# A change to a kernel

A Trainium2 kernel in raw Bass. Each change is traced through the code before it is run; then its result is given, and at the end why.

## The inputs

From the reference program:

~~~python
D_MODEL = 1024
BATCH = 1
SEQ = 1024
DEPTH = 1
MEM_LEN = 256
N_MLSTM_HEADS = 4
MLSTM_HEAD_DIM = 128
MLSTM_WIDTH = N_MLSTM_HEADS * MLSTM_HEAD_DIM
CONV_WIDTH = 4
MLSTM_CHUNK = 128
N_DIFF_HEADS = 4
DIFF_QK_DIM = 64
DIFF_V_DIM = 2 * DIFF_QK_DIM
DIFF_WIDTH = N_DIFF_HEADS * DIFF_V_DIM
Q_BLOCK = 128
N_MEM_HEADS = 4
MEM_HEAD_DIM = 128
MEM_WIDTH = N_MEM_HEADS * MEM_HEAD_DIM
MIX_WIDTH = MLSTM_WIDTH + DIFF_WIDTH + MEM_WIDTH
IN_WIDTHS = (MLSTM_WIDTH, MLSTM_WIDTH, MLSTM_WIDTH,
             2 * N_DIFF_HEADS * DIFF_QK_DIM, 2 * N_DIFF_HEADS * DIFF_QK_DIM, DIFF_WIDTH, DIFF_WIDTH,
             MEM_WIDTH, MEM_WIDTH)
IN_WIDTH = 4608
NORM_EPS = 1e-6
_first_inputs = first_inputs
_narrow_inputs = first_inputs
CHUNK = 64
LEFT_CHUNKS = 8
BAND = (LEFT_CHUNKS + 1) * CHUNK
ATT_HEADS = 8
ATT_HEAD_DIM = 64
ATT_WIDTH = ATT_HEADS * ATT_HEAD_DIM
MAX_REL_DIST = 128
SGU_CHUNK = 128
SGU_GROUPS = 4
SGU_WIDTH = 512
SGU_GROUP_DIM = SGU_WIDTH // SGU_GROUPS
def setup_inputs(seed=0):
    out = dict(first_inputs(seed))
    for name, value in second_inputs(seed + 1).items():
        if name != "x":
            out[name + "_2"] = value
    for name, value in third_inputs(seed + 2).items():
        if name != "x":
            out[name + "_3"] = value
    return out
def setup_inputs(seed=0):
    import zlib
    import numpy as np
    out = dict(_drawn_inputs(seed))
    spreads = {}
    factors = {}
    for name, (base, spread) in spreads.items():
        noise = np.random.default_rng([zlib.crc32(name.encode()), seed]).standard_normal(out[name].shape)
        drawn = base * np.exp(spread * noise) if base else spread * noise
        out[name] = __import__('jax').numpy.asarray(drawn.astype(out[name].dtype))
    for name, factor in factors.items():
        out[name] = (out[name] * factor).astype(out[name].dtype)
    return out
~~~

## The kernel

This version passes the check below. Parts that the changes do not touch are left out, as marked.

~~~python
import math
from contextlib import ExitStack
import concourse.bass as bass
from concourse import mybir
from concourse.alu_op_type import AluOpType as ALU
F32 = mybir.dt.float32
F32R = mybir.dt.float32r
ACT = mybir.ActivationFunctionType
AX = mybir.AxisListType.X
P = 128
D = 1024
KB = D // P
T = 1024
NT = T // P
HALF = 512
BANK = 512
QUAD = 4 * BANK
TILES = 16
# ... lines 19 to 36 left out
def plan(blocks):
    tiles, where = [], {}
    slot = quad = 0
# ... lines 40 to 46 left out
    def feature(name, w, col, outs, ks=range(KB)):
        add(name, [(w, k, col + o) for o in range(outs) for k in ks], outs // 2)
    def token(name, w, col, outs, quads=2):
# ... lines 50 to 89 left out
    at = 0
# ... lines 91 to 108 left out
    def wait(self, n=None):
# ... lines 110 to 117 left out
def build(nc, xT, memT, stream, params, wqkv, sgu, bias2, lru_w, metaT, outT, o_scr, h_scr, blocks=(1, 2, 3)):
    TL, WH = plan(blocks)
    NSLOT = len(TL) // TILES
    with ExitStack() as ctx:
# ... lines 122 to 133 left out
        def L(name, n):
            return S(name), LATER[name][1] + n
# ... lines 136 to 145 left out
        def at(name, offset, shape, dt=F32):
            return nc.alloc_sbuf_tensor_at(name, shape, dt, offset=base + offset)
        ps = ctx.enter_context(nc.psum_tensor("ps", [P, 8 * BANK], F32))
        RAW = at("raw", 0, [P, 2, TILES, P])
        WHI = at("whi", 16384, [P, 2, TILES, P], F32R)
        WLO = at("wlo", 32768, [P, 2, TILES, P], F32R)
        X = 49152
        XHI = at("xhi", X, [P, KB, T], F32R)
        XLO = at("xlo", X + 32768, [P, KB, T], F32R)
        C = X + 66560
        PAR = at("par", C, [P, NPARAM])
        A = C + 8512
# ... lines 158 to 163 left out
        def par(name, j=0, n=1, rows=slice(0, P)):
            return PAR[rows, PARAMS[name][0] + j:PARAMS[name][0] + j + n]
# ... lines 166 to 168 left out
        EPSC = par("eps")
# ... lines 170 to 172 left out
        def free(quad):
            return S(f"quad_free{quad % 2}")
        def freed(quad, ob, loop=None):
# ... lines 176 to 179 left out
        def weights_high(act, n):
            s, r = SHARED[n], SHARED[n] % 2
            act.wait_ge(raw_loaded[r], 16 * (s // 2 + 1))
            act.wait_ge(slot_used, s - 1)
            for t in (slice(0, TILES // 2), slice(TILES // 2, TILES)):
                nc.scalar.activation(WHI[:, r, t], RAW[:, r, t], ACT.Copy).then_inc(S("hi_by_act"), 1)
        quad_ready, split_done, slot_used, hi_done = S("quad_ready"), S("split_done"), S("slot_used"), S("hi_done")
        raw_loaded = [S("raw_loaded0"), S("raw_loaded1")]
        norm_counts = dict(sq=0, add=0, sum=0, root=0, recip=0, diag=0, inv=0, x=0, hi=0, lo=0, kept=0)
        def norm_set(name, src, n, gain, scr, before, nb=KB, hi=None, lo=None, out=None, bank=0, spread_at=None,
                     tiles=None, weight=None):
            N = dict(bank=QUAD * ((before + 1) % 2) + BANK * bank, src=src, n=n, gain=gain, nb=nb, hi=hi, lo=lo, out=out, before=dict(norm_counts),
                     weight=weight, eps=None)
# ... lines 193 to 204 left out
        def of(N, step, n):
            return S("norm_" + step), N["before"][step] + n
        def norm_square(act, N, b):
            if b >= 3:
                act.wait_ge(*of(N, "add", b - 2))
            dst = N["acc"][:, :] if b == 0 else N["sq"][:, b % 2, :]
            scale = N["weight"](b) if N["weight"] else 1.0
            nc.scalar.activation(dst, N["src"](b), ACT.Square, scale=scale).then_inc(S("norm_sq"), 1)
        def norm_add(dve, N, b):
            if b == 0:
                return
            dve.wait_ge(*of(N, "sq", b + 1))
            if b >= 2:
                dve.wait_ge(*of(N, "add", b - 1))
            nc.vector.tensor_tensor(N["acc"][:, :], N["acc"][:, :], N["sq"][:, b % 2, :], ALU.add)\
# ... lines 220 to 225 left out
        def norm_columns(pe, N):
            pe.wait_ge(*of(N, "add", N["nb"] - 1))
            for j, w in norm_tiles(N):
                mm = nc.tensor.matmul(ps[0:w, N["bank"] + j:N["bank"] + j + 1], N["acc"][:, P * j:P * j + w],
                                      par("ones", 0, 1), start=True, stop=True)
            mm.then_inc(S("norm_sum"), 1)
        def norm_spread(pe, N):
            pe.wait_ge(*of(N, "diag", 1))
            for c in range(0, N["n"], HALF):
                w, rows = min(HALF, N["n"] - c), min(P, N["n"])
                mm = nc.tensor.matmul(ps[:, N["bank"] + c:N["bank"] + c + w], ONES[0:rows, :], N["diag"][0:rows, c:c + w],
                                      start=True, stop=True)
            mm.then_inc(S("norm_inv"), 1)
        def norm_root(act, N):
            act.wait_ge(*of(N, "sum", 1))
            tiles, rows = len(norm_tiles(N)), min(P, N["n"])
            nc.scalar.activation(NCOL[0:rows, 0:tiles], ps[0:rows, N["bank"]:N["bank"] + tiles], ACT.Sqrt, bias=(N["eps"] or EPSC)[0:rows, :],
                                 scale=1.0 / (N["nb"] * P)).then_inc(S("norm_root"), 1)
        def raw_high(act, N, b):
            nc.scalar.activation(N["hi"](b), N["src"](b), ACT.Copy, scale=N["gain"](b)).then_inc(S("norm_hi"), 1)
        def raw_low(dve, N, b):
            dve.wait_ge(*of(N, "hi", b + 1))
            nc.vector.scalar_tensor_tensor(N["lo"](b), N["src"](b), N["gain"](b), N["hi"](b).bitcast(F32),
                                           ALU.mult, ALU.subtract).then_inc(S("norm_lo"), 1)
        def norm_keep(act, N):
            act.wait_ge(*of(N, "inv", 1))
            nc.scalar.activation(N["kept"][:, :], ps[:, N["bank"]:N["bank"] + N["n"]], ACT.Copy).then_inc(S("norm_kept"), 1)
        def norm_diag(dve, N):
            tiles, rows = len(norm_tiles(N)), min(P, N["n"])
            dve.wait_ge(*of(N, "root", 1))
            nc.vector.reciprocal(NCOL[0:rows, 0:tiles], NCOL[0:rows, 0:tiles]).then_inc(S("norm_recip"), 1)
            dve.wait_ge(*of(N, "recip", 1))
            nc.vector.tensor_tensor(N["diag"][0:rows, :].rearrange("p (j t) -> p j t", j=tiles),
                                    IDENT[0:rows, 0:rows].unsqueeze(1).to_broadcast([rows, tiles, rows]),
                                    NCOL[0:rows, 0:tiles].unsqueeze(2).to_broadcast([rows, tiles, rows]), ALU.mult)\
                .then_inc(S("norm_diag"), 1)
        def norm_inv(dve, N, made=False):
            if not made:
                norm_diag(dve, N)
            dve.wait_ge(*of(N, "inv", 1))
            return ps[:, N["bank"]:N["bank"] + N["n"]]
        def norm_apply(dve, N, following=None, made=False):
            inv = norm_inv(dve, N, made)
            for b in range(N["nb"] + 1):
                if b < N["nb"]:
                    dst = N["out"](b) if N["out"] else N["sq"][:, b % 2, :]
                    if not N["out"] and b >= 2:
                        dve.wait_ge(*of(N, "lo", b - 1))
# ... lines 274 to 277 left out
                if b >= 1 and not N["out"]:
                    dve.wait_ge(*of(N, "hi", b))
                    nc.vector.tensor_tensor(N["lo"](b - 1), N["sq"][:, (b - 1) % 2, :], N["hi"](b - 1).bitcast(F32),
                                            ALU.subtract).then_inc(S("norm_lo"), 1)
        def norm_again(dve, N, first, end):
            for b in range(first, end):
                if b >= 2:
                    dve.wait_ge(*of(N, "lo", KB + b - 1))
# ... lines 286 to 289 left out
        def norm_low_again(dve, N, b):
            dve.wait_ge(*of(N, "hi", KB + b + 1))
            nc.vector.tensor_tensor(N["lo"](b), N["again"][:, b % 2, :], N["hi"](b).bitcast(F32), ALU.subtract)\
                .then_inc(S("norm_lo"), 1)
        def norm_hi_again(act, N, last_raw):
            act.wait_ge(quad_ready, last_raw + 1)
            for b in range(KB):
                act.wait_ge(*of(N, "x", b + 1))
                nc.scalar.activation(N["hi"](b), N["again"][:, b % 2, :], ACT.Copy).then_inc(S("norm_hi"), 1)
        def norm_hi(act, N):
            for b in range(N["nb"]):
                act.wait_ge(*of(N, "x", b + 1))
                nc.scalar.activation(N["hi"](b), N["sq"][:, b % 2, :], ACT.Copy).then_inc(S("norm_hi"), 1)
        early_step = (S("early"), 1)
        def slot_start(pe, slot, loop):
            pe.wait_ge(split_done, up(slot + 1, loop))
        def quad_start(pe, quad, loop=None):
            n = 2 * (quad // 2)
# ... lines 308 to 324 stand in the diff
                        slot_start(pe, s, sloop)
                    if ready and o == 0:
                        pe.wait_ge(*ready(n))
                    w_hi, w_lo = WHI[:, r, t % TILES, :], WLO[:, r, t % TILES, :]
                    for m, (w, x) in enumerate(((w_hi, xhi), (w_hi, xlo), (w_lo, xhi))):
                        for a, width, c in chunks:
                            mm = nc.tensor.matmul(ps[:, c0 + c:c0 + c + width], w, x(k, a, width),
                                                  start=(n == 0 and m == 0), stop=(n == len(ks) - 1 and m == 2))
                            if first and (s > 0 or sloop is not None) and not (given_back and t == 0):
                                mm.then_inc(slot_used, 1)
# ... lines 335 to 341 stand in the diff
                    mm.then_inc(*early_step)
        def down_tiles(pe, where, n, ready, sloop, qloop, early=False):
            slot, quad = where
            order = [(o, k) for o in range(4) for k in range(n - 1)] + [(o, n - 1) for o in range(4)]
            order += [(o, k) for o in range(4, 8) for k in range(n)]
            for o, k in order:
                q = quad + o // 2
                if k == 0 and o % 2 == 0:
                    quad_start(pe, q, qloop)
                c0 = QUAD * (q % 2) + 2 * BANK * (o % 2)
                t = o * n + k
                s, r = slot + t // TILES, (slot + t // TILES) % 2
                first = t % TILES == 0
                if first:
                    slot_start(pe, s, sloop)
                if o == 0:
                    pe.wait_ge(*ready(k))
                w_hi, w_lo = WHI[:, r, t % TILES, :], WLO[:, r, t % TILES, :]
                for m, (w, x) in enumerate(((w_hi, hhi), (w_hi, hlo), (w_lo, hhi))):
                    for a, c in ((0, 0), (HALF, BANK)):
                        mm = nc.tensor.matmul(ps[:, c0 + c:c0 + c + HALF], w, x(k, a, HALF),
                                              start=(k == 0 and m == 0), stop=(k == n - 1 and m == 2))
                        if first:
                            mm.then_inc(slot_used, 1)
                        first = False
                if k == n - 1 and o % 2 == 1:
                    mm.then_inc(quad_ready, 1)
                elif early and k == n - 1 and o == KB - 2:
                    mm.then_inc(*early_step)
        def token_tiles(pe, where, xhi, xlo, nt=NT, tiles=None, given_back=(0, 1)):
            slot, quad = where
            for i in range(2):
                s = slot + i
                r = s % 2
                slot_start(pe, s, None)
                first = s > 0 and i in given_back
                for tt in tiles or range(nt):
                    q = quad + tt // 4
# ... lines 380 to 382 left out
                    for kk in range(4):
                        k = 4 * i + kk
                        w_hi = WHI[:, r, 4 * kk:4 * kk + 4, :].rearrange("p a b -> p (a b)")
                        w_lo = WLO[:, r, 4 * kk:4 * kk + 4, :].rearrange("p a b -> p (a b)")
                        for m, (x, w) in enumerate(((xhi, w_hi), (xhi, w_lo), (xlo, w_hi))):
                            mm = nc.tensor.matmul(ps[:, c:c + BANK], x(k, P * tt, P), w, start=(k == 0 and m == 0),
                                                  stop=(k == KB - 1 and m == 2))
                            if first:
                                mm.then_inc(slot_used, 1)
                            first = False
                    if i == 1 and (tt % 4 == 3 or tt == nt - 1):
                        mm.then_inc(quad_ready, 1)
        xhi = lambda k, a, w: XHI[:, k, a:a + w]
        xlo = lambda k, a, w: XLO[:, k, a:a + w]
        if 1 in blocks:
            XS = at("x_in", A, [P, KB, T])
# ... lines 399 to 420 left out
        def _(pool):
            def split(r, loads, done, used):
                pool.wait_ge(raw_loaded[r], loads)
                if used is not None:
                    pool.wait_ge(slot_used, used)
                for piece in range(PIECES_W):
                    t = slice(TILES // PIECES_W * piece, TILES // PIECES_W * (piece + 1))
                    if piece == 0:
                        one = par("ones", 0, P).unsqueeze(1).to_broadcast([P, TILES // PIECES_W, P])
                        nc.gpsimd.tensor_tensor(WHI[:, r, t], RAW[:, r, t], one, ALU.mult).then_inc(hi_done, 1)
                    else:
                        nc.gpsimd.tensor_copy(WHI[:, r, t], RAW[:, r, t]).then_inc(hi_done, 1)
# ... lines 433 to 462 left out
        if 1 in blocks:
            NRM1 = norm_set("n1", lambda b: XS[:, b, :], T, lambda b: par("norm_g", b), A + 32768, WH["x_m"][1],
# ... lines 465 to 494 left out
            GD = small("g_d", [P, 4])
            SM = small("soft", [P, 4, 8])
# ... lines 497 to 513 left out
            NRMM = norm_set("nm", lambda b: MS[:, b, :], MEM, lambda b: par("mem_norm_g", b), A + 81920, WH["mem_k"][1],
                            hi=lambda b: MXH[:, b, :], lo=lambda b: MXL[:, b, :])
# ... lines 516 to 526 left out
            HX = at("x_again", X + 16384, [P, KB, T])
            STEPS = [(h, j) for h, order in enumerate((range(NT), (0, 1, 2, 3, 4, 6, 5, 7), (0, 1, 2, 3, 4, 7, 6, 5),
                                                                 (6, 7, 5, 4, 3, 2, 1, 0)))
                     for j in order]
# ... lines 531 to 541 left out
            return 2 * BANK * ((2 * i + m) % 3)
        def cross_scores(j):
            return 2 * BANK * (j % 2)
        def work(n):
            return 2 * BANK + 2 * BANK * (n % 2)
# ... lines 547 to 553 stand in the diff
            quad_start(pe, WH["o_m"][1] + 2)
            for n in range(13):
                if n < 12:
                    h = n % 4
                    kind = n // 4
# ... lines 559 to 584 left out
            token_tiles(pe, WH["o_m"], xhi, xlo, tiles=range(4, NT), given_back=(1,))
            pe.wait_ge(S("rows_a"), 6)
            for c in range(NT):
                for n, row in enumerate((R3, R0, R2)):
# ... lines 589 to 638 left out
            slot, quad = WH["q_d"]
# ... lines 640 to 652 left out
            last = WH["v_d"][1] + 1
# ... lines 654 to 664 left out
            for i in range(n_steps + 3):
                if i < n_steps:
# ... lines 667 to 669 left out
                    for c in range(0, n, HALF):
                        w = min(HALF, n - c)
                        for m in range(2):
# ... lines 673 to 675 left out
                            if i == c == m == 0:
                                mm.then_inc(slot_used, 1)
# ... lines 678 to 708 left out
            feature_tiles(pe, WH["mem_k"], 4, range(KB), mhi, mlo, chunks=mem_chunk, ready=lambda n: of(NRMM, "lo", n + 1),
                          given_back=True, before={(2, 0): lambda: pe.wait_ge(S("d_od"), 2 * H1)})
            token_tiles(pe, WH["mem_v"], mhi, mlo, nt=2)
            feature_tiles(pe, WH["q_c"], 4, range(KB), xhi, xlo)
            last = WH["q_c"][1] + 1
# ... lines 714 to 742 left out
        def act_block1(act):
# ... lines 744 to 831 left out
            def exponentials(i, m):
# ... lines 833 to 837 left out
                nc.scalar.activation(buf[:, 0:n], ps[:, scores_at(i, m):scores_at(i, m) + n], ACT.Exp,
                                     bias=SM[:, i % 4, 2 + m:3 + m], scale=-1.0,
# ... lines 840 to 864 left out
            for g in range(2 * H1):
# ... lines 866 to 873 left out
                nc.scalar.activation(PR[:, 4 + g // 2, HALF * (g % 2):HALF * (g % 2 + 1)], ps[:, c:c + BANK], ACT.Copy,
                                     scale=GD[:, g // 2:g // 2 + 1]).then_inc(S("d_od"), 1)
# ... lines 876 to 931 left out
        def dve_block1(dve):
# ... lines 933 to 1161 left out
            for b in range(KB):
# ... lines 1163 to 1165 left out
                else:
                    dve.wait_ge(quad_ready, q + 1)
# ... lines 1168 to 1183 left out
        def pe_group(pe, k, n, up_where, down_where, blocks_before, loop, N=None, early=False):
            sl = loop and (loop[0], loop[1])
            ql = loop and (loop[0], loop[2])
            outs = 2 * n if k == "f2" else n
            before = N and {(0, 7): lambda: norm_columns(pe, N), (1, 2): lambda: norm_spread(pe, N),
                            (2, 0): lambda: pe.wait_ge(*of(N, "kept", 1))}
            if N and k == "f2":
                before[0, 7] = lambda: (norm_columns(pe, N), meta_columns(pe))
                before[1, 2] = lambda: (norm_spread(pe, N), meta_spread(pe))
                before[3, 0] = lambda: pe.wait_ge(*L("meta_step", 8))
            feature_tiles(pe, up_where, outs, range(KB), xhi, xlo, sloop=sl, qloop=ql, o_per_quad=outs // n,
                          before=before, ready=N and (lambda m: of(N, "lo", m + 1)))
# ... lines 1196 to 1204 left out
        def act_group(act, k, n, up_quad, blocks_before, loop, N=None):
            ql, bl = loop and (loop[0], loop[2]), loop and (loop[0], n)
            for j in range(n):
# ... lines 1208 to 1211 left out
                elif not N:
                    act.wait_ge(quad_ready, up(q + 1, ql))
# ... lines 1214 to 1219 left out
        def relu_raw(dve, N, j, q):
            dve.wait_ge(quad_ready, q + 1)
# ... lines 1222 to 1224 left out
        def dve_group(dve, k, n, up_quad, down_quad, blocks_before, loop, stream_tile, after=None, first=None):
            ql, bl = loop and (loop[0], loop[2]), loop and (loop[0], n)
            for j in range(n):
# ... lines 1228 to 1230 left out
                if k == "f2" and first:
                    dve.wait_ge(quad_ready, q + 1)
# ... lines 1233 to 1250 left out
            for b in range(KB):
# ... lines 1252 to 1256 left out
                if after and b == KB - 2:
                    dve.wait_ge(*L("early", 2 if k == "f2" else 3))
                else:
                    dve.wait_ge(quad_ready, up(q + 1, ql))
# ... lines 1261 to 1272 left out
        def pe_groups(pe, k, N):
            at_group, end, tail, slots, quads = layer(k)
            pe_group(pe, k, 4, *at_group(0), 0, None, N)
            pe.wait_ge(*of(N, "lo", 2 * KB))
            with pe.Fori(1, end) as i:
                pe_group(pe, k, 4, *at_group(0), 0, (i, slots, quads))
            for g, n, blocks_before in tail:
                pe_group(pe, k, n, *at_group(g), blocks_before, None, early=g == tail[-1][0])
        def act_groups(act, k, N):
            at_group, end, tail, slots, quads = layer(k)
            act_group(act, k, 4, at_group(0)[0][1], 0, None, N)
            act.wait_ge(*of(N, "lo", 2 * KB))
# ... lines 1285 to 1297 left out
        if 2 in blocks:
# ... lines 1299 to 1301 left out
            x2_low = lambda b: XLO[:, 4 + b, :] if b < 4 else XLB[:, b - 4, :]
            x2hi, x2lo = (lambda k, a, w: x2_high(k)[:, a:a + w]), (lambda k, a, w: x2_low(k)[:, a:a + w])
            NRM2 = norm_set("n2", lambda b: HX[:, b, :], T, lambda b: GG2[:, b:b + 1], 0, WH["q_2"][1], hi=x2_high, lo=x2_low,
                            tiles=(at("squares_2", X + 49152, [P, 2, T]), at("n2_acc", X + 57344, [P, T])[:, :],
                                   at("n2_diag", A + 8192, [P, T])[:, :]),
                            weight=lambda b: W2[:, b:b + 1])
# ... lines 1308 to 1314 stand in the diff
            BIAS = at("bias_2", A + 49152, [P, HEADS2, SPAN])
            P2 = at("p_2", A + 69632, [P, 4, SPAN])
            PT2 = at("p_t2", A + 79872, [P, 3, SPAN])
            AT = at("att", A, [P, 4, T])
            ATH = at("att_hi", X + 16384, [P, 4, T], F32R)
# ... lines 1320 to 1329 left out
            SGW = at("sgu_w", A + 81920, [P, 1024])
# ... lines 1331 to 1338 left out
            NRMG = norm_set("n2g", lambda b: H2[:, b, :], T, lambda b: par("norm_ffn_2", b), A + 32768, WH["up_2_0"][1],
                            hi=lambda b: XHI[:, b, :], lo=lambda b: XLO[:, b, :], spread_at=A + 81920)
            ahi, alo = (lambda k, a, w: ATH[:, k, a:a + w]), (lambda k, a, w: ATL[:, k, a:a + w])
            shi, slo = (lambda k, a, w: SH[:, k, a:a + w]), (lambda k, a, w: SL[:, k, a:a + w])
            STEPS2 = [(j, h) for j in range(NT) for h in range(HEADS2)]
        def span(j):
            n = min(P * (j + 1), SPAN)
            return P * (j + 1) - n, n, SPAN - n
# ... lines 1347 to 1353 stand in the diff
            last = WH["v_2"][1] + 1
            quad_start(pe, last + 1)
            quad_start(pe, last + 2)
            n_steps, n_pairs = len(STEPS2), len(STEPS2) // 2
            def turn(s):
# ... lines 1359 to 1397 left out
            for pair in range(2):
                feature_tiles(pe, WH[f"gate_0{pair}"], 4, range(KB), x2hi, x2lo)
                feature_tiles(pe, WH[f"branch_0{pair}"], 4, range(4), ahi, alo,
                              ready=(lambda n: (S("att_lo"), n + 1)) if pair == 0 else None)
            token_tiles(pe, WH["vs_2"], x2hi, x2lo)
            feature_tiles(pe, WH["u_2"], 4, range(KB), x2hi, x2lo)
            last = WH["u_2"][1] + 1
# ... lines 1405 to 1414 left out
            for pair in range(2):
                feature_tiles(pe, WH[f"gate_1{pair}"], 4, range(KB), x2hi, x2lo)
                feature_tiles(pe, WH[f"branch_1{pair}"], 4, range(4), shi, slo,
                              ready=(lambda n: (S("sgu_lo_done"), n + 1)) if pair == 0 else None)
            feature_tiles(pe, WH["out_2"], 8, range(KB), ohi, olo, ready=lambda n: (S("mg_lo"), n + 1), last=S("mg_used"))
            pe_groups(pe, "f2", NRMG)
        def act_block2(act):
# ... lines 1422 to 1425 left out
            for b in range(0, KB, 2):
                act.wait_ge(*L("e_x", b + 2))
                act.dma_start(h_blocks[:, b:b + 2, :], HX[:, b:b + 2, :]).then_inc(S("h_spilled"), 16)
            act.wait_ge(S("bias_loaded"), 16)
            nc.scalar.activation(BIAS[:, :, :], BIAS[:, :, :], ACT.Copy, scale=-1.0).then_inc(S("bias_turned"), 1)
            for name, dst, scale in (("q_2", Q2, -(64.0 ** -0.5)), ("k_2", K2, 1.0)):
# ... lines 1432 to 1434 left out
                for b in range(4):
                    q = q0 + b // 2
                    act.wait_ge(quad_ready, q + 1)
                    nc.scalar.activation(dst[:, b, :], half(q, b % 2), ACT.Copy, scale=scale).then_inc(free(q), 1)
            q0 = WH["v_2"][1]
            for s in range(2):
                act.wait_ge(quad_ready, q0 + s + 1)
# ... lines 1442 to 1461 left out
            def gates(branch, pair):
                q0 = WH[f"gate_{branch}{pair}"][1]
                for b in range(4):
                    q = q0 + b // 2
                    act.wait_ge(quad_ready, q + 1)
                    if pair:
                        before = WH[f"branch_{branch}0"][1] + b // 2
                        act.wait_ge(free(before), freed(before, b % 2))
                    nc.scalar.activation(SG[:, b, :], half(q, b % 2), ACT.Sigmoid,
                                         bias=par("b_gate_2", 8 * branch + 4 * pair + b)).then_inc(free(q), 1)
# ... lines 1472 to 1479 left out
            for s in range(2):
                act.wait_ge(quad_ready, q0 + s + 1)
# ... lines 1482 to 1486 left out
            nc.scalar.activation(MV2[:, :, 1], MV2[:, :, 1], ACT.Sqrt, bias=EPSC).then_inc(S("vs_sd"), 1)
            q0 = WH["u_2"][1]
            for b in range(4):
                q = q0 + b // 2
                act.wait_ge(quad_ready, q + 1)
# ... lines 1492 to 1545 left out
        def dve_block2(dve):
# ... lines 1547 to 1577 left out
            def merge(branch, pair, blocks=range(4)):
                for b in blocks:
                    q, o = WH[f"branch_{branch}{pair}"][1] + b // 2, 4 * pair + b
                    gate = WH[f"gate_{branch}{pair}"][1] + b // 2
                    dve.wait_ge(quad_ready, q + 1)
# ... lines 1583 to 1612 left out
            for g in range(4):
# ... lines 1614 to 1617 left out
                bias = SGW[:, HALF + P * g:HALF + P * (g + 1)].unsqueeze(1).to_broadcast([P, NT, P])
# ... lines 1619 to 1646 left out
            for b in range(KB):
                q = WH["out_2"][1] + b // 2
                dve.wait_ge(quad_ready, q + 1)
# ... lines 1650 to 1665 left out
            dve.wait_ge(*of(NRMG, "kept", 1))
# ... lines 1667 to 1672 left out
            def after(b):
                norm_add(dve, NRM3, b)
                final_add(dve, LAST, b)
# ... lines 1676 to 1680 left out
        if 3 in blocks:
# ... lines 1682 to 1688 left out
            W3 = small("square_weights_3", [P, KB])
# ... lines 1690 to 1692 left out
            FCOL = small("final_columns", [P, KB])
            weight_step, meta_step = (S("weight_step"), 1), (S("meta_step"), 1)
            XH3 = at("xhi3", X, [P, KB, LW], F32R)
            XL3 = at("xlo3", X + 33280, [P, KB, LW], F32R)
            FIRST3 = WH[PAIRS3[0][0]][1]
            SCR3 = at("scratch_3", X, [P, KB, LW])
# ... lines 1699 to 1710 stand in the diff
                pe.wait_ge(*L("meta_step", 1))
                for b in range(KB):
                    mm = nc.tensor.matmul(ps[0:META, META_AT:META_AT + 1], MSQ[:, b, :], par("ones", 0, 1),
                                          start=(b == 0), stop=(b == KB - 1))
                mm.then_inc(*meta_step)
# ... lines 1716 to 1719 left out
            def final_square(act, F, b):
                wait_later(act, F["names"][1], b - F["ahead"])
                dst = F["acc"] if b == 0 else F["sq"](b)
                nc.scalar.activation(dst, F["src"](b), ACT.Square).then_inc(S(F["names"][0]), 1)
            def final_add(dve, F, b):
                if b == 0:
                    return
                dve.wait_ge(*L(F["names"][0], b + 1))
                wait_later(dve, F["names"][1], b - 1)
                nc.vector.tensor_tensor(F["acc"], F["acc"], F["sq"](b), ALU.add).then_inc(S(F["names"][1]), 1)
# ... lines 1730 to 1736 stand in the diff
                pe.wait_ge(*L(F["names"][2], 4))
                for a in range(0, T, HALF):
                    mm = nc.tensor.matmul(ps[:, F["at"] + a:F["at"] + a + HALF], ONES, F["diag"][:, a:a + HALF],
                                          start=True, stop=True)
                mm.then_inc(S(F["names"][2]), 1)
            def double_high(act, N, F):
                for b in range(KB):
                    act.wait_ge(*of(N, "x", b + 1))
# ... lines 1745 to 1751 stand in the diff
                for b in range(KB + 1):
                    if b < KB:
                        if b >= 2:
                            dve.wait_ge(*of(N, "lo", b - 1))
                        nc.vector.scalar_tensor_tensor(N["again"][:, b % 2, :], N["src"](b), N["gain"](b), inv, ALU.mult, ALU.mult)\
                            .then_inc(S("norm_x"), 1)
                    if b >= 1:
                        dve.wait_ge(*of(N, "hi", b))
                        nc.vector.tensor_tensor(N["lo"](b - 1), N["again"][:, (b - 1) % 2, :], N["hi"](b - 1).bitcast(F32),
                                                ALU.subtract).then_inc(S("norm_lo"), 1)
                    if b == 2:
                        dve.wait_ge(*L(F["names"][2], 2))
                        nc.vector.reciprocal(FCOL[:, :], FCOL[:, :]).then_inc(S(F["names"][2]), 1)
                        dve.wait_ge(*L(F["names"][2], 3))
                        nc.vector.tensor_tensor(F["diag"].rearrange("p (j t) -> p j t", j=NT),
                                                IDENT.unsqueeze(1).to_broadcast([P, NT, P]),
                                                FCOL[:, :].unsqueeze(2).to_broadcast([P, NT, P]), ALU.mult)\
                            .then_inc(S(F["names"][2]), 1)
                dve.wait_ge(*L(F["names"][2], 5))
                for b in order:
                    nc.vector.scalar_tensor_tensor(F["src"](b), F["src"](b), F["gain"](b), ps[:, F["at"]:F["at"] + T],
                                                   ALU.mult, ALU.mult).then_inc(S(F["names"][3]), 1)
            x3hi, x3lo = (lambda k, a, w: XH3[:, k, a:a + w]), (lambda k, a, w: XL3[:, k, a:a + w])
# ... lines 1775 to 1782 left out
            TI = at("l_i", A + 70784, [P, LW])
            TU = at("l_u", A + 74944, [P, LW])
# ... lines 1785 to 1794 left out
            THIRDS = ((0, 348), (348, 346), (694, 346))
# ... lines 1796 to 1800 left out
            NRMP = norm_set("n3p", lambda b: H3[:, b, :], T, lambda b: par("norm_mlp_g_3", b), A + 54336, WH["up_3_0"][1],
                            hi=lambda b: XHI[:, b, :], lo=lambda b: XLO[:, b, :], bank=2, spread_at=A + 81920)
# ... lines 1803 to 1806 left out
            QUAD3 = {("l" if k == "g" and i >= 12 else k, b): FIRST3 + i for i, (k, b) in enumerate(TRIOS)}
            LRU_SUM, CC_SUM = (0, 1, 2, 4), (3, 5, 6, 7)
            MINE, OTHER = QUAD * (WH["out_3b"][1] % 2), QUAD * ((WH["out_3b"][1] + 1) % 2)
            PIECES = [(g, a, w) for a, w in ((0, HALF), (HALF, HALF), (T, META)) for g in range(2)]
        def trio(q, a=0, w=T):
            c = 3 * BANK * (q % 2)
            return ps[:, c + a:c + a + w]
# ... lines 1814 to 1820 stand in the diff
                pe.wait_ge(free(q), 2 * (q // 2))
            c0 = 3 * BANK * (q % 2)
            if o == 0:
# ... lines 1824 to 1833 stand in the diff
                        mm = nc.tensor.matmul(ps[:, c0 + BANK * i:c0 + BANK * i + width], w, x(k, a, width),
                                              start=(k == 0 and m == 0), stop=(k == KB - 1 and m == 2))
# ... lines 1836 to 1841 stand in the diff
                n = len(PIECES) * b + i
                wait(pe, S("l_gate"), n - 1)
                c = BANK * (6 + n % 2)
                nc.tensor.matmul(ps[:, c:c + w], LRUW[:, g, b, :], TX[:, piece_cols(a, w)], start=True, stop=True)\
                    .then_inc(S("l_piece"), 1)
        def pe_block3(pe):
# ... lines 1848 to 1855 stand in the diff
            pe_gates(pe, 0)
            pe_out(pe, "vg_1", 0)
            pe_out(pe, "vg_1", 1)
            pe_out(pe, "x_2", 0)
            pe_gates(pe, 1)
            pe_out(pe, "x_2", 1)
            pe_out(pe, "vg_2", 0)
            pe_out(pe, "vg_2", 1)
            pe_gates(pe, 2)
            pe_out(pe, "vg_3", 0)
            pe_out(pe, "vg_3", 1)
            pe_out(pe, "g_0", 0)
            pe_gates(pe, 3)
            pe_out(pe, "g_0", 1)
            pe_out(pe, "g_2", 0)
            pe_out(pe, "g_2", 1)
            last = QUAD3["l", 3]
            for q in (last - 1, last):
                pe.wait_ge(free(q), 2 * (q // 2) + 2)
            pe.wait_ge(S("l_gate"), 4 * len(PIECES))
            def row_sums(s, c, b, *more):
                pe.wait_ge(*L("m_sq", s + 1))
                for a in range(0, T, HALF):
                    for row, x in ((0, SQ3[:, s % 2, :]),) + more:
                        mm = nc.tensor.matmul(ps[row:row + 1, c + a:c + a + HALF], par("ones", 0, 1), x[:, a:a + HALF],
# ... lines 1881 to 1885 left out
            def columns(row, c):
# ... lines 1887 to 1890 left out
            def spread(diag, c):
                for a in range(0, T, HALF):
                    mm = nc.tensor.matmul(ps[:, c + a:c + a + HALF], ONES, diag[:, a:a + HALF], start=True, stop=True)
# ... lines 1894 to 1899 left out
            columns(0, OTHER).then_inc(S("l_cols"), 1)
# ... lines 1901 to 1903 left out
            slot = WH["out_3a"][0]
            def lru_half(o, between=None):
                c0 = MINE + 2 * BANK * (o % 2)
                wait_later(pe, "lh_kept", o - 1)
                for k in range(4):
# ... lines 1909 to 1917 left out
                    w_hi, w_lo = WHI[:, r, t % TILES, :], WLO[:, r, t % TILES, :]
                    for m, (w, x) in enumerate(((w_hi, xhi), (w_hi, xlo), (w_lo, xhi))):
                        for a in (0, HALF):
                            mm = nc.tensor.matmul(ps[:, c0 + a:c0 + a + HALF], w, x(k, a, HALF),
                                                  start=(k == 0 and m == 0), stop=False)
                            if first:
                                mm.then_inc(slot_used, 1)
# ... lines 1925 to 1930 left out
            def cc_columns():
                pe.wait_ge(*L("cc_rows", 1))
                columns(32, OTHER)
                columns(0, OTHER + BANK).then_inc(S("cc_cols"), 1)
# ... lines 1935 to 1952 left out
            def rms_columns():
                pe.wait_ge(*L("cc_rroot", 1))
                columns(0, OTHER + 2 * BANK).then_inc(S("r_cols"), 1)
# ... lines 1956 to 1958 left out
            feature_tiles(pe, WH["out_3b"], 8, range(4, 8), xhi, xlo, ready=lambda n: L("cc_lo", n + 1), last=S("cc_used"),
                          before={(1, 0): rms_sums, (1, 2): rms_columns, (2, 0): rms_spread, (3, 0): lambda: pe.wait_ge(*L("cc_inv_kept", 1))})
            pe_groups(pe, "f3", NRMP)
            norm_sum(pe, NRME)
        def act_block3(act):
# ... lines 1964 to 1978 left out
            def keep(kind, b, dst, pad, func):
                q = QUAD3[kind, b]
                act.wait_ge(quad_ready, q + 1)
# ... lines 1982 to 1998 left out
            def long_first(b):
                act.wait_ge(S("c_gated"), b + 1)
                nc.scalar.activation(CCO[:, b, :], CC[:, b, META:META + T], ACT.Identity, bias=par("cc_conv_b_3", b),
                                     scale=par("cc_conv_w_3", b)).then_inc(S("cc_first"), 1)
            def short_first(b):
# ... lines 2004 to 2006 left out
                nc.scalar.activation(TX[:, :], XL_[:, b, 0:LW], ACT.Identity, bias=par("lru_conv_b_3", b),
                                     scale=par("lru_conv_w_3", b)).then_inc(S("l_first"), 1)
            def rates(b):
                wait(act, S("l_scan"), b)
                for i, (g, a, w) in enumerate(PIECES):
# ... lines 2012 to 2014 left out
                    dst, bias = (TU, par("lru_gate_a_b_3", b)) if g == 0 else (TI, par("lru_gate_x_b_3", b))
# ... lines 2016 to 2098 left out
            def keep_half(o):
                act.wait_ge(*L("lh_ready", o + 1))
                c0 = MINE + 2 * BANK * (o % 2)
# ... lines 2102 to 2118 left out
            for b in range(4):
                act.wait_ge(*L("cc_moved", 2 * (b + 1)))
                nc.scalar.activation(CCO[:, b, :], CCO[:, b, :], ACT.Silu, bias=par("cc_ln_b_3", b),
                                     scale=par("cc_ln_g_3", b)).then_inc(S("cc_silu"), 1)
# ... lines 2123 to 2379 left out
        at, n = PARAMS[name]
# ... lines 2381 to 2425 left out
~~~

## The check

Each version is built for the chip and then run in the instruction-level simulator with its race detector on. The run must end, and the outputs must be finite and agree with the reference within bounds. A version can fail by a data race, a semaphore race, a deadlock, NaN or inf, wrong values, a read of memory that it has not written, or a refusal by the build. The simulator fills memory that was never written with NaN and refuses most reads of bytes that still belong to an earlier tile.

## Change 1, to the kernel above

~~~diff
--- before.py
+++ after.py
@@ -308,17 +308,21 @@
             if loop is not None or n > 0:
                 pe.wait_ge(free(quad), up(n, loop))
         def feature_tiles(pe, where, outs, ks, xhi, xlo, chunks=((0, HALF, 0), (HALF, HALF, BANK)), ready=None,
-                          qloop=None, sloop=None, o_per_quad=2, before=None, last=None, given_back=False, early=False):
+                          qloop=None, sloop=None, o_per_quad=2, before=None, last=None, given_back=False, early=False,
+                          in_turn=False):
             slot, quad = where
-            t = 0
-            for o in range(outs):
+            blocks_in = list(enumerate(ks))
+            order = [(o, [b]) for b in blocks_in for o in range(2)] if in_turn else []
+            order += [(o, blocks_in) for o in range(2 if in_turn else 0, outs)]
+            for o, some in order:
                 q = quad + o // o_per_quad
-                if o % o_per_quad == 0:
+                if o % o_per_quad == 0 and some[0][0] == 0:
                     quad_start(pe, q, qloop)
                 c0 = QUAD * (q % 2) + 2 * BANK * (o % o_per_quad)
-                for n, k in enumerate(ks):
+                for n, k in some:
                     if before and (o, n) in before:
                         before[o, n]()
+                    t = o * len(blocks_in) + n
                     s, r = slot + t // TILES, (slot + t // TILES) % 2
                     first = t % TILES == 0
                     if first:
@@ -335,7 +339,8 @@
                             first = False
                     if last and o == outs - 1 and n < len(ks) - 1:
                         mm.then_inc(last, 1)
-                    t += 1
+                if some[-1][0] < len(ks) - 1:
+                    continue
                 if o % o_per_quad == o_per_quad - 1:
                     mm.then_inc(quad_ready, 1)
                 elif early and o == outs - 2:
@@ -547,7 +552,7 @@
         def pe_block1(pe):
             pe.wait_ge(S("par_loaded"), 16)
             norm_sum(pe, NRM1)
-            feature_tiles(pe, WH["x_m"], 4, range(KB), xhi, xlo, ready=lambda n: of(NRM1, "lo", n + 1))
+            feature_tiles(pe, WH["x_m"], 4, range(KB), xhi, xlo, ready=lambda n: of(NRM1, "lo", n + 1), in_turn=True)
             token_tiles(pe, WH["o_m"], xhi, xlo, tiles=range(0, 4), given_back=(0,))
             pe.wait_ge(S("wqkv_loaded"), 16)
             quad_start(pe, WH["o_m"][1] + 1)
@@ -1308,7 +1313,7 @@
             NRM2["again"] = at("t_2", A, [P, 2, T])
             FIRST = dict(src=lambda b: HX[:, b, :], gain=lambda b: par("final_g", b), sq=lambda b: SIL[:, :], ahead=1,
                          acc=at("first_acc", X + 61440, [P, T])[:, :], diag=at("diag_first", A + 12288, [P, T])[:, :],
-                         at=NRM2["bank"] + 2 * BANK, names=("e_sq", "e_add", "e_step", "e_x"))
+                         at=NRM2["bank"] + 2 * BANK, columns=NRM2["bank"] + 2 * BANK, names=("e_sq", "e_add", "e_step", "e_x"))
             Q2 = at("q_2", A, [P, 4, T])
             K2 = at("k_2", X + 16384, [P, 4, T])
             V2 = at("v_2", X + 32768, [P, NT, HALF])
@@ -1347,7 +1352,7 @@
         def pe_block2(pe):
             norm_sum(pe, NRM2)
             final_columns(pe, FIRST)
-            feature_tiles(pe, WH["q_2"], 4, range(KB), x2hi, x2lo, ready=lambda n: of(NRM2, "lo", n + 1),
+            feature_tiles(pe, WH["q_2"], 4, range(KB), x2hi, x2lo, ready=lambda n: of(NRM2, "lo", n + 1), in_turn=True,
                           before={(0, 6): lambda: final_spread(pe, FIRST), (2, 0): lambda: pe.wait_ge(*L("e_x", KB))})
             feature_tiles(pe, WH["k_2"], 4, range(KB), x2hi, x2lo)
             token_tiles(pe, WH["v_2"], x2hi, x2lo)
@@ -1699,12 +1704,12 @@
             NRM3 = norm_set("n3", lambda b: H2I[:, b, :], T, lambda b: GG3[:, b:b + 1], 0, FIRST3,
                             hi=lambda b: XH3[:, b, META:LW], lo=lambda b: XL3[:, b, META:LW],
                             tiles=(SCR3[:, 0:2, META:LW], SCR3[:, 2, META:LW], SCR3[:, 3, META:LW]),
-                            weight=lambda b: W3[:, b:b + 1])
+                            weight=lambda b: W3[:, b:b + 1], bank=6 - 4 * ((FIRST3 + 1) % 2))
             NRM2["eps"] = NRM3["eps"] = EPS2[:, :]
             FSQ, FACC = SCR3[:, 4:6, META:LW], SCR3[:, 6, META:LW]
             NRM3["again"] = at("t_3", A + 32768, [P, 2, T])
             LAST = dict(src=lambda b: H2I[:, b, :], gain=lambda b: par("norm_final_2", b), sq=lambda b: FSQ[:, b % 2, :], ahead=2,
-                        acc=FACC, diag=at("diag_final", A + 40960, [P, T])[:, :], at=6 * BANK,
+                        acc=FACC, diag=at("diag_final", A + 40960, [P, T])[:, :], at=6 * BANK, columns=5 * BANK + 400,
                         names=("f_sq", "f_add", "final_step", "f_x"))
             SPILL = (0, 1, 4, 5, 2, 3, 6, 7)
             def meta_columns(pe):
@@ -1730,7 +1735,7 @@
             def final_columns(pe, F):
                 pe.wait_ge(*L(F["names"][1], KB - 1))
                 for j in range(NT):
-                    mm = nc.tensor.matmul(ps[:, F["at"] + j:F["at"] + j + 1], F["acc"][:, P * j:P * (j + 1)], par("ones", 0, 1),
+                    mm = nc.tensor.matmul(ps[:, F["columns"] + j:F["columns"] + j + 1], F["acc"][:, P * j:P * (j + 1)], par("ones", 0, 1),
                                           start=True, stop=True)
                 mm.then_inc(S(F["names"][2]), 1)
             def final_spread(pe, F):
@@ -1745,7 +1750,7 @@
                     nc.scalar.activation(N["hi"](b), N["again"][:, b % 2, :], ACT.Copy).then_inc(S("norm_hi"), 1)
                     if b == 0:
                         act.wait_ge(*L(F["names"][2], 1))
-                        nc.scalar.activation(FCOL[:, :], ps[:, F["at"]:F["at"] + NT], ACT.Sqrt, bias=EPSC, scale=1.0 / D)\
+                        nc.scalar.activation(FCOL[:, :], ps[:, F["columns"]:F["columns"] + NT], ACT.Sqrt, bias=EPSC, scale=1.0 / D)\
                             .then_inc(S(F["names"][2]), 1)
             def double_apply(dve, N, F, order):
                 inv = norm_inv(dve, N)
@@ -1814,7 +1819,7 @@
         def piece_cols(a, w):
             s = 0 if a == T else a + META
             return slice(s, s + w)
-        def pe_out(pe, name, o, ready=None, between=None):
+        def pe_out(pe, name, o):
             slot, quad = WH[name]
             r, q = slot % 2, quad + o
             if q >= 2:
@@ -1824,10 +1829,6 @@
                 slot_start(pe, slot, None)
             chunks = ((META, HALF), (META + HALF, HALF)) if name in ("g_0", "g_2") else THIRDS
             for k in range(KB):
-                if between and k == between[0]:
-                    between[1]()
-                if ready:
-                    pe.wait_ge(*ready(k))
                 w_hi, w_lo = WHI[:, r, KB * o + k, :], WLO[:, r, KB * o + k, :]
                 for m, (w, x) in enumerate(((w_hi, x3hi), (w_hi, x3lo), (w_lo, x3hi))):
                     for i, (a, width) in enumerate(chunks):
@@ -1836,6 +1837,26 @@
                         if o == k == m == i == 0 and slot > 0:
                             mm.then_inc(slot_used, 1)
             mm.then_inc(quad_ready, 1)
+        def pe_pair(pe, name, ready, between):
+            slot, quad = WH[name]
+            for q in (quad, quad + 1):
+                pe.wait_ge(free(q), 2 * (q // 2))
+            slot_start(pe, slot, None)
+            for k in range(KB):
+                if k == KB - 1:
+                    between()
+                pe.wait_ge(*ready(k))
+                for o in range(2):
+                    c0 = 3 * BANK * ((quad + o) % 2)
+                    w_hi, w_lo = WHI[:, slot % 2, KB * o + k, :], WLO[:, slot % 2, KB * o + k, :]
+                    for m, (w, x) in enumerate(((w_hi, x3hi), (w_hi, x3lo), (w_lo, x3hi))):
+                        for i, (a, width) in enumerate(THIRDS):
+                            mm = nc.tensor.matmul(ps[:, c0 + BANK * i:c0 + BANK * i + width], w, x(k, a, width),
+                                                  start=(k == 0 and m == 0), stop=(k == KB - 1 and m == 2))
+                            if o == k == m == i == 0:
+                                mm.then_inc(slot_used, 1)
+                    if k == KB - 1:
+                        mm.then_inc(quad_ready, 1)
         def pe_gates(pe, b):
             pe.wait_ge(S("l_conv"), 3 * (b + 1))
             for i, (g, a, w) in enumerate(PIECES):
@@ -1848,8 +1869,9 @@
             norm_sum(pe, NRM3)
             final_columns(pe, LAST)
             pe.wait_ge(*L("meta_step", 10))
-            pe_out(pe, "vg_0", 0, lambda n: of(NRM3, "lo", n + 1), (6, lambda: final_spread(pe, LAST)))
-            pe_out(pe, "vg_0", 1)
+            pe.wait_ge(*L(LAST["names"][2], 2))
+            pe_pair(pe, "vg_0", lambda n: of(NRM3, "lo", n + 1),
+                    lambda: (pe.wait_ge(*of(NRM3, "x", KB)), final_spread(pe, LAST)))
             pe_out(pe, "x_0", 0)
             pe_out(pe, "x_0", 1)
             pe.wait_ge(S("lru_w_loaded"), 16)
~~~

### Trace

1. Hunks in order.
 - `feature_tiles`: new `in_turn`; the loop becomes `order` of (o, [(n, k)]); `t = o * len(blocks_in) + n`; an early `continue` before `quad_ready`.
 - `pe_block1`: `x_m` uses `in_turn`.
 - `FIRST`: new key `columns`, equal to its `at`.
 - `pe_block2`: `q_2` uses `in_turn`.
 - `NRM3`: new `bank=6 - 4 * ((FIRST3 + 1) % 2)`.
 - `LAST`: `columns=5 * BANK + 400`, `at` stays 6*BANK.
 - `final_columns` and the Sqrt in `double_high`: use `columns`.
 - `pe_out`: loses `ready` and `between`.
 - `pe_pair`: new; banks 0 to 5, `free`, `split_done`, `slot_used`, `quad_ready`.
 - `pe_block3`: waits for `final_step` 2, then `pe_pair`.

2. `feature_tiles` without `in_turn`. `order` is (0, all), (1, all), and so on. `some[0][0] == 0` always holds, so `quad_start` fires at the same o. `t` equals the old running count: o=1, n=0 gives 8, o=2 gives 16. `some[-1][0]` is `len(ks) - 1`, so the `continue` never fires. The old behaviour is kept, including `range(4, 8)` as `ks`, since n comes from `enumerate`.

3. With `in_turn`, outs=4, KB=8: (0,0), (1,0), (0,1), (1,1), ..., (0,7), (1,7), then o=2 and o=3 whole. `quad_start` fires at (0,0) and at o=2. At (1,0) o%2 is 1, so there is no start, but the same quad is already owned. For n=0..6 the `continue` skips the signals. At (0,7), o%2 is 0 and `early` is false: nothing. At (1,7) `quad_ready` rises once, on the last matmul. One increment per quad, as before.

4. Do two open groups spoil each other's accumulation? `c0 = QUAD*(q%2) + 2*BANK*(o%2)`: o=0 holds relative banks 0 and 1, o=1 holds 2 and 3. The Trainium skill's PSUM page says a first-matmul flag clears bits over one whole bank on the quadrants written. The four banks are distinct, so neither group clears the other. `start` is n==0, m==0 per o, and `stop` is n==7, m==2. Closed.

5. Weights and activations. t=0 is the only slot first among o=0 and o=1, so `slot_start` and `slot_used` happen once at (0,0). `split_done` covers the whole slot, so tile 8 is there when (1,0) uses it at once. The ready wait is `if ready and o == 0`; (1,n) follows (0,n) in the same PE stream, so x block n is already awaited. Next slot at t=16, o=2. Closed.

6. `x_m` banks: `NRM1` sits in the other quad from its first quad, by `QUAD * ((before + 1) % 2)`, so early writes to banks 2 and 3 of the first quad do not meet DVE's read of the inverse. `quad_start` of the second quad is where it was, at o=2.

7. `q_2`: `FIRST` spreads into `NRM2["bank"] + 2*BANK`, the upper half of the other quad. At (0,6) `final_spread` waits step 4. Can that hang? Step 4 is DVE's diag at b==2 of `double_apply`; step 2 comes from ACT at b==0, step 1 from PE before the tiles. None of these needs a `q_2` matmul. Then the (2,0) hook waits `e_x` KB before the other quad is overwritten; (2,0) still comes after all of o=0 and o=1. Closed.

8. `NRM3` bank. FIRST3 odd: QUAD*0 + 6 = bank 6. FIRST3 even: QUAD + 2 = bank 6. Either way the inverse of width 1024 fills banks 6 and 7, and its sum columns sit in bank 6. Are those banks still being read by the tail of block 2? `norm_columns` waits `norm_add` KB-1, which follows squares of all eight source blocks, themselves made from the last PSUM results. So the last drains are complete.

9. `LAST["at"]` is also 6*BANK, so `final_spread` overwrites the `NRM3` inverse. Does DVE still read it? `inv` is read by the eight `scalar_tensor_tensor` of `double_apply`, each raising `norm_x`. The hook reads `pe.wait_ge(*of(NRM3, "x", KB)), final_spread(pe, LAST)`, hence after the eighth. Later DVE steps use `again`, `hi` and `lo` in SBUF until `final_step` 5, which this spread raises. The overlap closes on that new wait.

10. Could that wait hang? DVE's x number 8 needs lo 6, which needs hi 6; ACT raises hi from x. ACT's only PE need is step 1, raised in `final_columns` before. PE stops at k=7 until x reaches 8, which is independent of PE. `final_step` 4 comes after b==2. DVE's wait for 5 comes after its loop, and PE reaches the spread. No cycle.

11. `LAST` columns: 5*512+400 to +407, inside bank 5. `pe_pair` writes bank 5 as its odd quad's third chunk, width 346, columns 0 to 345; bytes do not overlap. A collision goes by bank, though: ACT's Sqrt reads bank 5 while PE might write it. Line: `pe.wait_ge(*L(LAST["names"][2], 2))`. Steps count columns 1, Sqrt 2, recip 3, diag 4, spread 5, so value 2 means the read is complete. It stands before `pe_pair`.

12. Could `final_columns` meet an older reader of bank 5? It waits `f_add` KB-1, again after all eight residual blocks. Metadata sums: `META_AT` is left out, but f2 already waits `meta_step` 8 at (3,0) before going on, and 10 is awaited before `pe_pair`. Where `META_AT` lies is not printed; no fault follows from what is printed. FCOL's 8 columns are written by one-column matmuls with `start=True`, all before the Sqrt reads.

13. `pe_pair` run: both quads wait `free(q), 2 * (q // 2)`, the same count `pe_out` used; the prior owners belong to block 2 and are drained. Trios: one parity at banks 0–2, the other at 3–5, 6 open banks, none shared. Per k: o=0 does 9 matmuls, then o=1. `slot_used` rises once at o=k=m=i=0; `slot > 0` holds behind blocks 1 and 2. Weight index KB*o+k covers 0..15. At k=7, o=0 raises `quad_ready` on its last matmul, then o=1: order and total match two `pe_out` calls.

14. SBUF under the norm: `XH3` shares rows with `SCR3`. ACT writes hi 6 over `FACC`, which PE reads in `final_columns`; ACT waits `final_step` 1 at b==0, so before that. Block 3's diag in row 3 is read by the norm spread before any x exists. Unchanged and closed.

15. After the pair, `pe_gates` uses banks 6 and 7, read last by DVE's `f_x` loop. It waits `l_conv`; the producing lines are left out, but the location of that read is the same as before the change. Remaining visible `pe_out` callers pass only name and o, matching the new signature.

16. Weighing: signals, counts and banks all reconcile. The riskiest new access is the spread into banks 6 and 7 over the live `NRM3` inverse, closed by the wait on `norm_x` KB; next is bank 5, closed by the wait on step 2. The forecast is that the version passes, with the residual doubt in unprinted `META_AT` and `norm_sum` lines.

Verdict before the run: it passes the check (chance of passing: 87 in 100).

### Result

The version passed the check. It also gave the right result on a Trainium2 chip.

## Why change 1 passed

A near version failed with a data race:

~~~text
PsumBankConflict: PSUM bank conflict (core 0): PE WRITE(ps) and the earlier Activation READ(ps) both use PSUM bank 5, partitions 0-31, and nothing orders them: the earlier instruction is Activation instruction #668 and engine PE is only synchronized with Activation instructions through #667.
Prior Instruction I-17584 : ACT Activation wait:S[d_sd]>=2 out=[dt.float32@final_columns_569_set:[[8, 128], [1, 8]]] in=[dt.float32@ps_set+2960:[[4096, 128], [1, 8]], dt.float32@par_54_set+1497:[[1498, 128], [1, 1]], 0.0009765625, 0] func=ActivationFunctionType.Sqrt  update:S[d_sd]++1
[cut]
~~~

From that version to this one:

~~~diff
--- before.py
+++ after.py
@@ -1870,4 +1870,5 @@
             final_columns(pe, LAST)
             pe.wait_ge(*L("meta_step", 10))
+            pe.wait_ge(*L(LAST["names"][2], 2))
             pe_pair(pe, "vg_0", lambda n: of(NRM3, "lo", n + 1),
                     lambda: (pe.wait_ge(*of(NRM3, "x", KB)), final_spread(pe, LAST)))
~~~

The place that the near version broke is PSUM bank 5. `LAST` now puts its square sums at `columns=5 * BANK + 400`, columns 400 to 407 of bank 5, and the Sqrt in `double_high` reads them. `pe_pair` starts both quads at k=0, and its odd quad's third chunk (columns 0 to 345) lies in the same bank. The bytes do not meet. The rule is the message's: accesses of one bank and quadrant by two engines must be ordered. The Trainium skill's PSUM page also counts collisions by bank.

`pe.wait_ge(*L(LAST["names"][2], 2))` supplies the order: columns raise the step to 1, the Sqrt to 2.

The near version lacks only that line. Its message names a Sqrt reading `ps_set+2960`, which is 5*512+400, with 8 columns. PE was ordered only through #667, likely the copy for `hi` 0, which the ready wait on `norm_lo` reaches; #668 is the Sqrt issued right after it. The PE writer is not named; it is likely `pe_pair` at k=0.

Before change 1 the columns stood at `6 * BANK`, outside both trios. The spread over the live `NRM3` inverse is closed by `of(NRM3, "x", KB)`; its removal is not run.

The trace in hindsight. The forecast was right. Step 11 decided it: it named the Sqrt's read of bank 5 against `pe_pair`'s third chunk and closed it with the wait for step 2; the near version's run confirms that hazard. Step 12 has a false phrase, "FCOL's 8 columns are written by one-column matmuls": those matmuls write `ps` at `F["columns"]`; `FCOL` is written by the Sqrt. Step 5's claim that `slot_used` happens once at (0,0) passes over the guard `s > 0 or sloop is not None`, under which slot 0 raises none; the change leaves that guard alone. Steps 12 and 15 rested on left-out lines (`META_AT`, the producers of `l_conv`); the pass reports no fault in either place in the run checked. Step 16 ranked the spread over banks 6 and 7 first and bank 5 second; no run tests that ranking.

To carry over. When a change moves a small PSUM result into a bank that later matmuls write at other columns, check by bank that the reader's own completion, not that of the instruction before it, is awaited before the first such matmul.
